# A change to a kernel

A Trainium2 kernel in raw Bass. Each change is traced through the code before it is run; then its result is given, and at the end why.

## The inputs

From the reference program:

~~~python
D_MODEL = 1024
BATCH = 1
SEQ = 512
DEPTH = 2
CTX_LEN = 256
GRID_W = 64
N_MOD = 9
ATTN_WIDTH = 512
CONV_WIDTH = 256
FOURIER_WIDTH = 256
MIX_WIDTH = ATTN_WIDTH + CONV_WIDTH + FOURIER_WIDTH
N_HEADS = 4
HEAD_DIM = 64
V_DIM = 2 * HEAD_DIM
QK_WIDTH = N_HEADS * 2 * HEAD_DIM
V_WIDTH = N_HEADS * V_DIM
ATTN_IN = 2 * QK_WIDTH + V_WIDTH
CONV_IN = 2 * CONV_WIDTH
IN_WIDTH = ATTN_IN + CONV_IN + FOURIER_WIDTH
CONV_K = 31
FOURIER_GROUPS = 4
FOURIER_GDIM = FOURIER_WIDTH // FOURIER_GROUPS
D_FF = 2816
ROPE_BASE = 10000.0
ROT_AXIS = HEAD_DIM // 2
Q_BLOCK = 128
EPS = 1e-6
kernel_name = "hybrid_diffattn_conformer_fnet_macaron_dit"
~~~

The reference program's inputs, by name, type and shape:

~~~text
x: float32 [1, 512, 1024]
c: float32 [1, 1024]
ctx: float32 [1, 256, 1024]
c_ctx: float32 [1024]
w_ada: float32 [2, 1024, 9216]
b_ada: float32 [2, 9216]
g_ffn1: float32 [2, 1024]
g_mix: float32 [2, 1024]
g_ffn2: float32 [2, 1024]
w_ffn1_gate: float32 [2, 1024, 2816]
w_ffn1_up: float32 [2, 1024, 2816]
w_ffn1_down: float32 [2, 2816, 1024]
w_ffn2_gate: float32 [2, 1024, 2816]
w_ffn2_up: float32 [2, 1024, 2816]
w_ffn2_down: float32 [2, 2816, 1024]
w_in: float32 [2, 1024, 2304]
lambda_q1: float32 [2, 64]
lambda_k1: float32 [2, 64]
lambda_q2: float32 [2, 64]
lambda_k2: float32 [2, 64]
g_subln: float32 [2, 128]
w_dw: float32 [2, 31, 256]
b_dw: float32 [2, 256]
g_conv_ln: float32 [2, 256]
b_conv_ln: float32 [2, 256]
w_pw: float32 [2, 256, 256]
b_pw: float32 [2, 256]
w_fourier: float32 [2, 256, 256]
b_fourier: float32 [2, 256]
w_out: float32 [2, 1024, 1024]
g_final: float32 [1024]
~~~

## The kernel

This version passes the check below. Parts that the changes do not touch are left out, as marked.

~~~python
import itertools
import math
from contextlib import ExitStack
import numpy as np
import concourse.bass as bass
from concourse import mybir
DEPTH = 2
D = 1024
LAT, CTX = 512, 256
TOK = LAT + CTX
KD = D // 128
FF = 2816
GW = 256
NG = FF // GW
HEADS = 4
HD = 64
# ... lines 17 to 28 left out
LINE = HALF + LAT + HALF + CTX + HALF
BOTH = ((0, LAT), (LAT, CTX))
ONLY_LAT = ((0, LAT),)
C_LAT = HALF
C_CTX = HALF + LAT + HALF
# ... lines 34 to 62 left out
PIECES = ((0, LAT, 0), (LAT, CTX, 1), (0, LAT // 2, 0), (LAT // 2, LAT // 2, 0))
def seg_order(q):
    return (1, 0) if len(segs_of(q)) == 2 else (3, 2)
def tokens_of(f):
    return sum(n for _, n in segs_of((0, 2, 3, 5)[f]))
# ... lines 68 to 75 left out
    return [(s, j) for s in seg_order(q) for j in range(KD)]
def out_order(l):
    first, second = seg_order(3 * l + 2)
    return [(v, s) for v in range(2) for s in range(len(mix_segs(l)))] + [(2, first), (3, first), (2, second), (3, second)]
def mix_segs(l):
# ... lines 81 to 99 stand in the diff
def attention_steps(l):
    return range(EARLY_UNITS, len(units_of(l)) + O_LAG)
def late_units(l):
    n = len(units_of(l))
    return range(attention_steps(l)[-1] - OT_LAG + 1, n, 2)
def pair_turned(l, i):
    u = i - OT_LAG
    return u - 1 if 0 < u < len(units_of(l)) and u % 2 else None
def units_before(l):
    return sum(len(units_of(x)) for x in range(l))
def segs_before(l):
    return sum(len(mix_segs(x)) for x in range(l))
def last_unit(l, h, s):
    return max(i for i, u in enumerate(units_of(l)) if u[:2] == (h, s))
OUT_ORDER = (2, 3, 0, 1)
class Plan:
    def __init__(self):
        self.n = 0
        self.bank = 0
        self.uses = [0] * 8
        self.slots = {}
        self.tiles = []
        self.raw = {}
        self.split = {}
# ... lines 124 to 133 left out
    def slot(self, key, bank=None):
        if bank is None:
            bank = self.bank
            self.bank = (bank + 1) % 8
        self.slots[key] = (self.n, bank, self.uses[bank])
        self.n += 1
        self.uses[bank] += 1
    def tile(self, key, split=True):
        self.raw[key] = len(self.tiles)
        self.tiles.append(key)
# ... lines 144 to 146 left out
        self.split[key] = self.nsplit
# ... lines 148 to 156 left out
    def occupants(self):
        held = [None] * CHUNKS
        for key, (at, n) in self.place.items():
            last = [held[c % CHUNKS] for c in range(at, at + n)]
            last = [self.lastuse[k] for k in last if k is not None]
            self.prior[key] = max(last, key=lambda slot: self.slots[slot][0]) if last else None
# ... lines 163 to 166 left out
    def ada(self, blocks):
        for kind in ("ada", "adaT"):
            for n, b in enumerate(blocks):
                self.slot((kind, 0, b), (self.bank + n) % 8)
    def first_ada(self):
# ... lines 172 to 180 left out
        for n, key in enumerate((("ada", 0, 1), ("adaT", 0, 1), ("ada", 0, 3), ("adaT", 0, 3))):
            self.slot(key, (self.bank + 4 + n) % 8)
    def halved_tile(self, w, f, g):
        self.tile((w, f, g), split=False)
# ... lines 185 to 190 left out
    def halved(self, w, f, g):
        banks = {}
        for n, p in enumerate(LAST_PRODUCTS if (w, g) == ("U", NG - 1) else PRODUCTS):
            key = (w + "p", f, g, p)
            self.slot(key, banks.get({2: 1, 3: 5, 4: 7}.get(p)))
            banks[p] = self.slots[key][1]
# ... lines 197 to 209 left out
    def side(self, f, n, ahead):
        if n in SIDE_GROUPS[f]:
            self.slot(("side", f, n), (self.bank + ahead) % 8)
# ... lines 213 to 218 left out
        after = (1, 3, 4, 6)[f]
# ... lines 220 to 269 left out
    def score(self, l, i):
        self.slots[("score", l, i)] = (self.n, None, None)
        self.n += 1
    def mix(self, l):
        ms = mix_segs(l)
        ns = len(ms)
        nt = sum(n for _, n in ms) // 128
# ... lines 277 to 295 left out
        for v in range(2):
            self.tile(("V", l, v))
            for t in range(TOK // 128):
                self.slot(("V", l, v, t))
            self.used(("V", l, v), ("V", l, v, TOK // 128 - 1))
        self.tile(("four", l))
        for t in range(nt):
            self.slot(("X", l, t))
# ... lines 304 to 310 stand in the diff
        if l == MIX_SIDE[0] // 2:
            place("side", *MIX_SIDE)
        for s in range(ns):
            place("mean", l, s)
        for j in range(2):
# ... lines 316 to 331 left out
        u = units_of(l)
        self.before_att.append(list(self.uses))
# ... lines 334 to 346 left out
        self.bank = 0
# ... lines 348 to 371 left out
def trunk(nc, a):
    F, R = mybir.dt.float32, mybir.dt.float32r
    ALU, ACT, AX = mybir.AluOpType, mybir.ActivationFunctionType, mybir.AxisListType
    plan = Plan()
    ctx = ExitStack()
    with ctx:
# ... lines 378 to 385 left out
        xT = sb("xT", [128, KD, TOK])
        h_at = used[0]
        h_hi = sb("h_hi", [128, KD, TOK], R)
        h_lo_at = used[0]
        h_lo = sb("h_lo", [128, KD, TOK], R)
# ... lines 391 to 407 left out
        nb = sb("nb", [128, 2, 2])
        sums_at = used[0]
        sums = sb("sums", [128, 2, 2])
        rs = sb("rs", [128, 2, 2])
        warm = sb("warm", [128, 1])
        S3 = 4 * TOK
        E = (used[0] + 31) // 32 * 32
        N = E + 16 * S3
        sqsum = at("sqsum", [128, TOK], F, N)
        std = at("std", [128, TOK], F, N + S3)
        w_sum = at("w_sum", [128, 3, CHUNK], F, N + 2 * S3)
        sq = at("sq", [128, 2, TOK], F, N + 2 * S3)
        def block_buffers(f):
# ... lines 421 to 423 left out
            slots = lambda k, dt, offset: at(f"{k}_{name}", [128, 4, n // 2], dt, offset)
# ... lines 425 to 457 left out
        xnat = at("xnat", [128, TOK // 128, D], F, E)
        part = at("part", [128, 2, 512], F, N + 6 * S3 + 8192)
        kT = at("kT", [128, HEADS, TOK], F, E)
        qT = at("qT", [128, HEADS, TOK], F, E + 4 * S3)
        vN = at("vN", [128, TOK // 128, QKW], F, E + 8 * S3)
        rope_c = at("rope_c", [128, LAT], F, E + 12 * S3)
        rope_s = at("rope_s", [128, LAT], F, E + 12 * S3 + 4 * LAT)
        small_tables = at("small_tables", [128, TILE], F, E + 12 * S3 + 8 * LAT)
        xN = at("xN", [128, TOK // 128, CONVW], F, N)
# ... lines 467 to 469 left out
        e0 = [at(f"e0_{i}", [128, TOK], F, N + offset) for i, offset in enumerate((2 * S3, 3 * S3, 0))]
        zT = at("zT", [128, 2, TOK], F, h_lo_at)
        f_odd = at("f_odd", [128, 2, TOK // 2], F, h_lo_at + 2 * S3)
        fold = [at(f"fold{l}", [128, LAT // 128, LAT], F, w_hi_at + 4 * CHUNK * (plan.place[("fold", l)][0] % CHUNKS))
                for l in range(DEPTH)]
        fT = at("fT", [128, 2, TOK], F, N)
        krope = at("krope", [128, LAT], F, N)
        csq = at("csq", [128, 2, TOK], F, h_at + 4 * S3)
        diag = at("diag", [128, TOK // 128, 128], F, h_at)
        pT = at("pT", [128, 2, TOK // 128, 128], F, h_lo_at)
        e1 = [at(f"e1_{i}", [128, TOK], F, offset) for i, offset in enumerate((E + 12 * S3, N + 8 * S3))]
# ... lines 481 to 493 left out
        a_lo = at("a_lo", [128, HEADS, TOK], R, E + 4 * S3)
        onat = at("onat", [128, LAT // 128, D], F, E)
        rstd_col = at("rstd_col", [128, LAT // 128], F, E + 8 * S3)
        sq_last = at("sq_last", [128, 2, 3, LAT // 2], F, N + 2 * S3)
        std_col = at("std_col", [128, LAT // 128], F, E + 8 * S3 + 32)
        gain_row = at("gain_row", [128, D // 2], F, N + 8 * S3)
        gain_diag = at("gain_diag", [128, KD // 2, 128], F, N + 8 * S3 + 2 * D)
        ps = ctx.enter_context(nc.psum_tensor("ps", [128, 8, 512], F))
        pflat = ps[:].rearrange("p b n -> p (b n)")
        def sem(name):
            return ctx.enter_context(nc.semaphore(name))
        products = sem("products")
# ... lines 506 to 552 left out
        cs_done = sem("cs_done")
        q_ready = sem("q_ready")
        pool_step = sem("pool_step")
        diag_ready = sem("diag_ready")
        osq_done = sem("osq_done")
        o_scaled = sem("o_scaled")
        head_hi_done = sem("head_hi_done")
        max_done = sem("max_done")
        exp_done = sem("exp_done")
        p_ready = sem("p_ready")
        mix_hi_done = sem("mix_hi_done")
        lam_dot = sem("lam_dot")
        lam_exp = sem("lam_exp")
        pad_zeroed = sem("pad_zeroed")
        block = ctx.enter_context(nc.Block())
        rounds = [PAIRS]
# ... lines 569 to 575 left out
        def number(key):
            return plan.slots[key][0] + 1
        def freed(key):
            return plan.slots[key][2] + 1
        def wait_products(eng, key, g=None, it=None):
            eng.wait_ge(products, number(key) if g is None else lin(number, key, g, it))
        def wait_bank(pe, key, g=None, it=None):
            k0 = key if g is None else key(g)
            use = plan.slots[k0][2]
            if use or it is not None:
                pe.wait_ge(bank_free[plan.slots[k0][1]], use if g is None else lin(lambda k: plan.slots[k][2], key, g, it))
        def wait_freed(eng, key, g=None, it=None):
            k0 = key if g is None else key(g)
            eng.wait_ge(bank_free[plan.slots[k0][1]], freed(key) if g is None else lin(freed, key, g, it))
        def bank_of(key):
            return plan.slots[key][1]
        def pt(key, n=512):
            return ps[:, plan.slots[key][1], 0:n]
# ... lines 594 to 603 left out
        def in_ring(w, key):
            at_, n = plan.place[key]
            return w[:, CHUNK * (at_ % CHUNKS):CHUNK * (at_ % CHUNKS + n)]
# ... lines 607 to 637 left out
        def hcount(q, j, s):
            i = seg_order(q).index(s)
# ... lines 640 to 642 left out
        def sqcount(q, s, j):
            return 16 * q + square_order(q).index((s, j)) + 1
        def addcount(q, s, j):
            o = square_order(q)
            last = ADDED if q == 3 * DEPTH else KD
            return 14 * q + sum(1 for x in o[:o.index((s, j)) + 1] if 0 < x[1] < last)
# ... lines 649 to 655 left out
        def side_number(key):
            return side_list.index(key)
# ... lines 658 to 660 left out
        def side_ops(key):
            return KD * sum(streams(k) for k in side_list[:side_number(key)])
# ... lines 663 to 665 left out
        def load_sizes(key):
            dst = raw_of(key)
            k = key[0]
            l = key[1]
            d8 = dst[:].rearrange("p (k n) -> p k n", k=KD)
            if k == "conv":
                c = key[2]
                out = []
                for i, at_ in enumerate((1536 + 128 * c, 1536 + 256 + 128 * c)):
                    out.append((a["w_in"][l, :, at_:at_ + 128].rearrange("(k p) n -> p k n", p=128),
                                d8[:, :, 128 * i:128 * i + 128]))
                return out
            if k == "out":
                at_, src = 256 * key[2], a["w_out"]
            else:
                at_ = {"four": 2048, "V": 1024, "K": 512, "Q": 0}[k] + (256 * key[2] if k != "four" else 0)
                src = a["w_in"]
# ... lines 683 to 707 left out
        def _(sp):
            def load_tokens(t, landed):
                src = a["x"][0, 128 * t:128 * t + 128, :] if t < 4 else a["ctx"][0, 128 * (t - 4):128 * (t - 4) + 128, :]
                sp.dma_start(xnat[:, t, :], src).then_inc(landed, 16)
# ... lines 712 to 714 left out
            for src, dst in ((a["vecc"], vstage[0:3 * KD, 2, :]), (a["sel"], sel[:])):
                sp.dma_start(dst, src).then_inc(cond_landed, 16)
            for t in range(4):
                load_tokens(t, x_landed)
            def load_ada(b, half):
                src = a["w_ada"][0, 512 * half:512 * half + 512, 512 * b:512 * b + 512]
                sp.dma_start(ada_buf[(b, half)][:].rearrange("p (k n) -> p k n", k=4),
                             src.rearrange("(k p) n -> p k n", p=128)).then_inc(ada_landed[(b, half)], 16)
# ... lines 723 to 725 left out
            def load_vectors():
                for src, dst in ((a["vec0"], vstage[0:NROW, 0, :]), (a["vec1"], vstage[0:NROW, 1, :])):
                    sp.dma_start(dst, src).then_inc(const_landed, 16)
                sp.dma_start(tapstage[:], a["vecw"]).then_inc(taps_landed, 16)
            def load_lambdas():
                src = a["lams"].broadcast_to((128, DEPTH * 4 * HD))
                sp.dma_start(lamv[:].rearrange("p l i n -> p (l i n)"), src).then_inc(lam_landed, 16)
# ... lines 733 to 743 left out
            def load(key):
# ... lines 745 to 749 left out
                for i, (src, dst) in enumerate(pairs):
                    sp.dma_start(dst, src).then_inc(raw_landed[plan.raw[key] % RAWS], 16)
# ... lines 752 to 762 left out
            def side(f, n, ks, it=None):
# ... lines 764 to 766 left out
                for k in ks:
# ... lines 768 to 772 left out
                    src = a["w_ada"][l, 128 * k:128 * k + 128, 512 * b:512 * b + 512] if it is None \
                        else a["w_ada"][l, 128 * k:128 * k + 128, col]
                    sp.dma_start(side_raw[k % 2][:], src).then_inc(side_landed[k % 2], 16)
# ... lines 776 to 808 left out
            def load_rope(l):
                wait_products(sp, ("d", 2 * l, NG - 1, KD - 1, last_slots(2 * l)[1]))
                for dst, name in ((rope_c[:], "rope_cos"), (rope_s[:], "rope_sin")):
                    sp.dma_start(dst, a[name]).then_inc(rope_landed, 16)
            def load_small(l):
                if l == 0:
                    sp.dma_start(dft[:], a["dft_groups"]).then_inc(dft_landed, 16)
                for i, src in enumerate((a["w_pw"][l, :, :], a["w_fourier"][l, :, :], a["dft_fold_ctx"])):
                    sp.dma_start(small_tables[:, 512 * i:512 * i + 512].rearrange("p (k n) -> p k n", k=2),
                                 src.rearrange("(k p) n -> p k n", p=128)).then_inc(small_landed, 16)
# ... lines 819 to 934 left out
        VECTORS = ((NROW, vstage[:, 0, :]), (NROW, vstage[:, 1, :]), (128, tapstage[:]), (3 * KD, vstage[:, 2, :]))
        mm = nc.tensor.matmul
# ... lines 937 to 943 left out
        def _(pe):
# ... lines 945 to 948 left out
            def stat(q, s):
# ... lines 950 to 952 left out
                mm(pt(("stat", q, s), n), ones[:], sqsum[:, o:o + n], start=True, stop=True).then_inc(products, 1)
            def stat_column(q, s):
# ... lines 955 to 958 left out
                for t in range(n // 128):
                    out = ps[:, bank_of(("stat", q, s)), t:t + 1]
                    at_ = slice(o + 128 * t, o + 128 * t + 128)
# ... lines 962 to 966 left out
            def ada_block(b):
                key = ("ada", 0, b)
                wait_bank(pe, key)
                for k in range(KD):
# ... lines 971 to 973 left out
                    src = ada_buf[home][:].rearrange("p (k n) -> p k n", k=4)
# ... lines 975 to 1035 left out
            def ffn(f):
# ... lines 1037 to 1041 left out
                def halved(w, g, it=None):
# ... lines 1043 to 1047 left out
                    for n, p in enumerate(LAST_PRODUCTS if (w, g) == ("U", NG - 1) else PRODUCTS):
                        wait_split(lambda x: (w, f, x, p), g, it)
                        if (w, g) == ("G", 2) and p in T_ORDER:
                            pe.wait_ge(t_ready, 4 * f + T_ORDER.index(p) + 1)
# ... lines 1052 to 1172 left out
            def rows(key, slots):
                wait_split(key)
                wh, wl = wk(key, KD)
                for t, slot in slots:
# ... lines 1177 to 1201 left out
            def turn_o(l, u):
                wait_bank(pe, ("OT", l, u))
                pe.wait_ge(o_scaled, units_before(l) + u + 2)
                for v in range(2):
                    last = nc.tensor.transpose(ps[:, bank_of(("OT", l, u)), 128 * v:128 * v + 128], onorm[:, (u + v) % 8, :], ident[:])
                last.then_inc(products, 1)
            def mix(l):
# ... lines 1209 to 1217 left out
                for v in range(2):
                    rows(("V", l, v), [(t, ("V", l, v, t)) for t in range(TOK // 128)])
                rows(("four", l), [(t, ("X", l, t)) for t in range(sum(n for _, n in ms) // 128)])
# ... lines 1221 to 1223 left out
                for v, s in out_order(l):
# ... lines 1225 to 1229 left out
                    for slots in ((outs,) if v == 0 else ((x,) for x in outs)):
                        for slot, _ in slots:
                            wait_bank(pe, slot)
                        for i, k in enumerate(order):
# ... lines 1234 to 1243 left out
                            for slot, col in slots:
# ... lines 1245 to 1248 left out
                        if slots[0][0] == ("out", l, 4, seg_order(q + 1)[1]):
                            stat(q + 1, seg_order(q + 1)[0])
            def fourier(l):
                ms = mix_segs(l)
                ns = len(ms)
                nt = sum(n for _, n in ms) // 128
# ... lines 1255 to 1257 left out
                def conv_mean():
                    pe.wait_ge(acc_ready, 2 * (l + 1))
                    for s, (o, n) in enumerate(ms):
                        ao = 0 if s == 0 else C_CTX - HALF
                        wait_bank(pe, ("mean", l, s))
                        for c in range(2):
                            last = mm(pt(("mean", l, s), n), ones[:], acc[:, c, ao:ao + n], start=(c == 0), stop=(c == 1))
                        last.then_inc(products, 1)
                def conv_var():
                    pe.wait_ge(csq_done, before + 2 * ns)
                    wait_bank(pe, ("var", l))
                    for t in range(nt):
                        for c in range(2):
                            last = mm(ps[:, bank_of(("var", l)), t:t + 1], csq[:, c, 128 * t:128 * t + 128], ones[:, 0:1],
                                      start=(c == 0), stop=(c == 1), skip_group_check=True)
                    last.then_inc(products, 1)
                def conv_spread():
                    pe.wait_ge(diag_ready, sum(n for x in range(l) for _, n in mix_segs(x)) // 128 + nt)
                    for s, (o, n) in enumerate(ms):
                        wait_bank(pe, ("cb", l, s))
                        for i in range(n // 128):
                            last = mm(ps[:, bank_of(("cb", l, s)), 128 * i:128 * i + 128], ones[:], diag[:, o // 128 + i, :],
                                      start=True, stop=True, skip_group_check=True)
                        last.then_inc(products, 1)
                def point_wise():
                    for p in range(2):
                        for s, (o, n) in enumerate(ms):
                            ao = 0 if s == 0 else C_CTX - HALF
                            wait_bank(pe, ("pw", l, p, s))
                            pe.wait_ge(cs_done, before + 2 * s + 2)
                            for c in range(2):
# ... lines 1289 to 1295 stand in the diff
                    side_product(MIX_SIDE[0], lambda x: x, MIX_SIDE[1])
                conv_mean()
                pe.wait_ge(dft_landed, 16)
                pe.wait_ge(small_landed, 48 * (l + 1))
                pe.wait_ge(fold_landed, 16 * (l + 1))
                wait_freed(pe, ("X", l, nt - 1))
                wait_freed(pe, ("X", l, nt - 2))
                for j in range(2):
                    for s, (o, n) in enumerate(ms):
# ... lines 1305 to 1307 left out
                        for k in range(nk):
                            table = fold[l][:, k, :] if s == 0 else small[:, 2, k, :]
                            last = mm(pt(key, n), xN[:, o // 128 + k, 128 * j:128 * j + 128], table,
# ... lines 1311 to 1315 left out
                for j in range(2):
                    for s, (o, n) in enumerate(ms):
# ... lines 1318 to 1320 left out
                        for i, x in enumerate((slice(0, m), slice(m, n))):
                            last = mm(ps[:, bank_of(key), x], dft[:, i, :], zT[:, j, o + x.start:o + x.stop],
# ... lines 1323 to 1326 left out
                for p in range(2):
                    for s, (o, n) in enumerate(ms):
                        key = ("Fo", l, p, s)
                        wait_bank(pe, key)
                        for j in range(2):
                            wait_freed(pe, ("F", l, j, s))
                            last = mm(pt(key, n), small[:, 1, j, 128 * p:128 * p + 128], fT[:, j, o:o + n],
                                      start=(j == 0), stop=(j == 1))
                        last.then_inc(products, 1)
# ... lines 1336 to 1342 stand in the diff
                    wait_freed(pe, ("K", l, h, 1))
                if need:
# ... lines 1345 to 1362 stand in the diff
                        turn_o(l, pair_turned(l, i))
                    if i < len(us):
                        score(l, i)
                    def turn_p(half):
# ... lines 1367 to 1369 left out
                        if half == 0:
                            pe.wait_ge(p_ready, u_before + u + 1)
                        for n, k in enumerate(range(3 * half, 3 * half + 3) if us[u][1] == 0 else range(2)):
                            last = nc.tensor.transpose(ps[:, 6, 128 * n:128 * n + 128], e0[u % 3][:, 128 * k:128 * k + 128], ident[:])
# ... lines 1374 to 1376 left out
                    if 0 <= i - O_LAG < len(us):
# ... lines 1378 to 1382 left out
                        for k in ks:
                            last = mm(ps[:, 7, 0:128], pT[:, u % 2, k if s == 0 else k - 4, :],
# ... lines 1385 to 1388 left out
                pe.wait_ge(exp_done, 2 * (u_before + len(us)))
            def turn_vector(i):
                wait_bank(pe, ("vec", i))
                n, src = VECTORS[i]
                nc.tensor.transpose(ps[:, bank_of(("vec", i)), 0:n], src[0:n], ident[0:n, 0:n]).then_inc(products, 1)
            pe.wait_ge(ident_landed, 16)
            for s in (1, 0):
                o, n = BOTH[s]
                pe.wait_ge(ctx_landed if s else x_landed, 16 * (n // 128))
                for j in range(KD):
                    key = ("xin", s, j)
                    wait_bank(pe, key)
                    for t in range(n // 128):
                        last = nc.tensor.transpose(ps[:, bank_of(key), 128 * t:128 * t + 128],
# ... lines 1403 to 1414 left out
            for i, t in enumerate(OUT_ORDER):
                if i == 1:
                    stat_column(3 * DEPTH, seg_order(3 * DEPTH)[1])
                for half in range(2):
                    key = ("xout", t, half)
                    wait_bank(pe, key)
                    for k in range(HK):
                        j = HK * half + k
                        wait_freed(pe, ("d", 2 * DEPTH - 1, NG - 1, j, seg_order(3 * DEPTH)[i // 2]))
                        out, x = ps[:, bank_of(key), 128 * k:128 * k + 128], xT[:, j, 128 * t:128 * t + 128]
                        if half == 0:
                            last = nc.tensor.transpose(out, x, ident[:])
                        else:
                            last = mm(out, x, gain_diag[:, k, :], start=True, stop=True, skip_group_check=True)
# ... lines 1429 to 1437 left out
        def _(act):
            steps = [0]
            def split(key, g=None, it=None):
                k0 = key if g is None else key(g)
                wait_landed(act, key, g, it)
                if plan.prior[k0] is not None:
                    prior = lambda k: number(plan.prior[k])
                    act.wait_ge(products, prior(k0) if g is None else lin(prior, key, g, it))
                act_fn(in_ring(w_hi, k0), raw_of(k0)[:], ACT.Copy).then_inc(w_hi_done, 1)
# ... lines 1447 to 1491 left out
            def ffn(f, nxt):
# ... lines 1493 to 1495 left out
                def taken(w, p, dst, g, it=None):
                    key = lambda x: (w + "p", f, x, p)
                    wait_products(act, key, g, it)
                    act_fn(dst, pt(key(g), n_half), ACT.Copy).then_inc(bank_free[bank_of(key(g))], 1)
# ... lines 1500 to 1517 left out
                def hid_high(g, it=None):
# ... lines 1519 to 1522 left out
                    for c in range(2):
# ... lines 1524 to 1529 left out
                        src = sil if g == 1 else pair_prod[g % 2]
                        act_fn(pair_hi[g % 2][:, 2 * c:2 * c + 2, :], src[:, 2 * c:2 * c + 2, :], ACT.Copy).then_inc(hid_hi_done, 1)
# ... lines 1532 to 1559 left out
                def parts(w, ps_, g, it=None):
                    for p in ps_:
                        split_part(w, f, p, g, it)
                def pair(x, it=None):
# ... lines 1564 to 1573 left out
                    else:
                        parts("D", (0, 1), x - 1, it)
                        gate_taken(5, x, it)
                        parts("D", (2, 3), x - 1, it)
                    gate_corner(x, it)
                    parts("U", (1, 6), x, it)
                    gate_rest(x, it)
                    parts("U", (5, 7, 2, 3, 4), x, it)
                    if last:
                        parts("D", range(4), x)
# ... lines 1584 to 1594 left out
                    parts("G", (1, 6, 5, 7, 2), y, it)
                    up_taken(1, x, it)
                    parts("G", (3, 4), y, it)
                    up_taken(5, x, it)
                    parts("U", (1, 6, 5, 7), y, it)
                    hid_high(x, it)
                    gate_taken(1, y, it)
                    parts("U", (2, 3), y, it)
                    gate_taken(5, y, it)
                    parts("U", (4,), y, it)
                    parts("G", (1,), z, it)
                    gate_corner(y, it)
                    parts("G", (6, 5), z, it)
                    gate_rest(y, it)
                    parts("G", (7,), z, it)
                    up_taken(1, y, it)
                    parts("G", (2, 3), z, it)
                    up_taken(5, y, it)
                    parts("G", (4,), z, it)
                    parts("D", (0, 1, 2), x, it)
# ... lines 1615 to 1617 left out
                parts("G", (1, 6, 5, 7), 2)
                std_silu(1, 1)
                hid_high(1)
                parts("G", (2, 3, 4), 2)
                parts("D", (0, 1, 2), 0)
# ... lines 1623 to 1650 left out
            def mix(l):
                ms = mix_segs(l)
                ns = len(ms)
                def copy(key, dst, n, scale=1.0):
                    wait_products(act, key)
                    act_fn(dst, pt(key, n), ACT.Copy, scale=scale).then_inc(bank_free[bank_of(key)], 1)
                nt = sum(n for _, n in ms) // 128
# ... lines 1658 to 1663 left out
                def queries(h):
                    for s, (o, n) in enumerate(ms):
                        copy(("Q", l, h, s), qT[:, h, o:o + n], n, HD ** -0.5)
                split(("conv", l, 0))
                for h in range(HEADS):
                    copy(("K", l, h, 1), kT[:, h, LAT:TOK], CTX)
                for h in (0, 1):
                    copy(("K", l, h, 0), kT[:, h, 0:LAT], LAT)
                split(("conv", l, 1))
                for h in (2, 3):
                    copy(("K", l, h, 0), kT[:, h, 0:LAT], LAT)
# ... lines 1675 to 1683 left out
                    queries(h)
                split(("four", l))
                for v in range(2):
                    for t in range(TOK // 128):
# ... lines 1688 to 1694 stand in the diff
                    k0, n = 3 * half, 3 if us[u][1] == 0 else 2
                    act_fn(pT[:, u % 2, k0:k0 + n, :], ps[:, 6, 0:128 * n].rearrange("p (k n) -> p k n", k=n),
# ... lines 1697 to 1711 stand in the diff
                    wait_freed(act, ("O", l, u))
                    if u_before + u >= 2:
                        act.wait_ge(osq_done, u_before + u - 1)
                    act_fn(ojunk[:, u % 2, :], onorm[:, u % 8, :], ACT.Square, accum_out=osq[:, u % 8:u % 8 + 1]).then_inc(osq_done, 1)
# ... lines 1716 to 1721 left out
                for t in range(nt):
                    copy(("X", l, t), xN[:, t, :], 256)
                for st in range(2):
                    exponent(0, st)
# ... lines 1726 to 1737 left out
                for st in range(2):
                    exponent(1, st)
                copy_z(1)
                for j in range(2):
                    for s, (o, n) in enumerate(ms):
                        key, m = ("F", l, j, s), n // 2
                        wait_products(act, key)
                        act_fn(f_odd[:, j, o // 2:o // 2 + m - 1], ps[:, bank_of(key), m + 1:n], ACT.Copy).then_inc(odd_copied, 1)
# ... lines 1746 to 1766 left out
                for i in range(EARLY_UNITS, len(us) + OT_LAG):
# ... lines 1768 to 1772 left out
                        copy_p(i - T_LAG, 0)
                    if i < len(us):
                        exponent(i, 0)
                    if 0 <= i - T_LAG < len(us) and us[i - T_LAG][1] == 0:
# ... lines 1777 to 1784 stand in the diff
                root_table()
                for j in range(4):
                    square(q, second, j)
                    square(q, first, j)
# ... lines 1789 to 1802 left out
            def take_vector(i, dst):
                wait_products(act, ("vec", i))
                act_fn(dst, ps[:, bank_of(("vec", i)), 0:VECTORS[i][0]], ACT.Copy).then_inc(bank_free[bank_of(("vec", i))], 1)
# ... lines 1806 to 1847 left out
        dve_ = nc.vector
        tt, stt = dve_.tensor_tensor, dve_.scalar_tensor_tensor
        @block.vector
        def _(dve):
# ... lines 1852 to 1859 left out
            def split(key, g=None, it=None):
                k0 = key if g is None else key(g)
                dve.wait_ge(w_hi_done, high_number(key) if g is None else lin(high_number, key, g, it))
                tt(in_ring(w_lo, k0), raw_of(k0)[:], in_ring(w_hi, k0).bitcast(F), ALU.subtract).then_inc(w_split, 1)
            def over_rms(q, s):
                o, n = PIECES[s][:2]
                wait_freed(dve, ("stat", q, s))
                step(dve_.reciprocal(rstd[:, o:o + n], std[:, o:o + n]))
# ... lines 1868 to 1884 left out
            def ada(blocks):
                for b in blocks:
                    key = ("adaT", 0, b)
                    wait_products(dve, key)
                    dve_.tensor_copy(mod[:, 0, 4 * b:4 * b + 4, :],
                                     ps[:, bank_of(key), 0:8].rearrange("p (j v) -> p j v", v=2)).then_inc(bank_free[bank_of(key)], 1)
# ... lines 1891 to 1938 left out
            def side_column(f, n, it=None):
# ... lines 1940 to 1948 left out
                at_ = 4 * b if it is None else it * 8 + 4 * b
                dve_.tensor_copy(mod[:, l, bass.ds(at_, 4), 0:vs],
                                 side_col[:, 0:4 * vs, 0].rearrange("p (v j) -> p j v", v=vs)).then_inc(side_done, 1)
            def ffn(f, nxt):
# ... lines 1953 to 2003 left out
                def bank_add(w, p, out, src, g, it=None):
                    key = lambda x: (w + "p", f, x, p)
                    dst = block_of(w, g)
                    wait_products(dve, key, g, it)
                    tt(dst[:, out, :], pt(key(g), n_half), dst[:, src, :], ALU.add).then_inc(bank_free[bank_of(key(g))], 1)
# ... lines 2009 to 2011 left out
                def corner(w, g, it=None):
# ... lines 2013 to 2016 left out
                    dst = block_of(w, g)
                    tt(dst[:, 3, :], dst[:, 3, :], dst[:, 1, :], ALU.add).then_inc(corner_done, 1)
# ... lines 2019 to 2062 left out
                def hid_low(g, it=None):
                    for c in range(2):
                        dve.wait_ge(hid_hi_done, lin(lambda x: hid_number(f, x, c), lambda x: x, g, it))
                        x = slice(2 * c, 2 * c + 2)
                        src = sil if g == 1 else pair_prod[g % 2]
                        tt(pair_lo[g % 2][:, x, :], src[:, x, :], pair_hi[g % 2][:, x, :].bitcast(F), ALU.subtract)\
                            .then_inc(hid_ready, 1)
                def half_add(x, js, it=None):
                    for j in js:
                        halves = ((0, n_half, 0),), ((n_half, LAT - n_half, 0), (LAT, CTX, 1))
                        for half, pieces in enumerate(halves if down_parts(f) == 2 else (((0, LAT, 0),),)):
                            key = lambda y: ("d", f, y, j, half)
                            wait_products(dve, key, x, it)
                            for o, n, v in pieces:
                                at_ = o - n_half * half
# ... lines 2078 to 2247 left out
            def inverse_rms(s):
                t, nt = PIECES[s][0] // 128, PIECES[s][1] // 128
                wait_freed(dve, ("stat", 3 * DEPTH, s))
                dve_.reciprocal(rstd_col[:, t:t + nt], std_col[:, t:t + nt]).then_inc(rstd_ready, 1)
# ... lines 2252 to 2262 left out
            def mix(l):
                ms = mix_segs(l)
                ns = len(ms)
                n_line = LAT if ns == 1 else LAT + HALF + CTX
# ... lines 2267 to 2271 left out
                for c in range(2):
                    for at0 in (0, C_LAT + LAT, C_CTX + CTX)[:ns + 1]:
                        step(dve_.memset(yline[:, c, at0:at0 + HALF], 0.0))
                def rotate(x, h, done, before):
                    step(dve_.stream_shuffle(krope[:], x[:, h, 0:LAT], SWAP))
                    settle()
                    step(tt(krope[:], krope[:], rope_s[:], ALU.mult))
                    step(tt(x[:, h, 0:LAT], x[:, h, 0:LAT], rope_c[:], ALU.mult))
                    settle()
                    tt(x[:, h, 0:LAT], x[:, h, 0:LAT], krope[:], ALU.add).then_inc(done, 1)
                def rotate_k(h):
# ... lines 2283 to 2285 left out
                    rotate(kT, h, k_ready, HEADS * l + h)
                def rotate_q(h):
# ... lines 2288 to 2293 left out
                    rotate(qT, h, q_ready, HEADS * l + h)
# ... lines 2295 to 2304 left out
                def tap(c, i):
                    w = wdw[:, 62 * l + 2 * i + c:62 * l + 2 * i + c + 1]
                    src = yline[:, c, i:i + n_line]
                    if i == 0:
# ... lines 2309 to 2311 left out
                        last_tap[c] = step(dve_.tensor_scalar(acc[:, c, 0:n_line], src, w, vcol[:, l, b0 + c:b0 + c + 1],
# ... lines 2313 to 2315 left out
                    ins = stt(out=acc[:, c, 0:n_line], in0=src, scalar=w, in1=acc[:, c, 0:n_line], op0=ALU.mult, op1=ALU.add)
# ... lines 2317 to 2354 left out
                us = units_of(l)
                u_before = units_before(l)
# ... lines 2357 to 2360 left out
                    col = ROW[name][0] + p
                    dve.wait_ge(mix_hi_done, before + p * ns + s + 1)
                    stt(out=h_lo[:, chunk0 + p, o:o + n], in0=pt(key, n), scalar=vcol[:, l, col:col + 1],
                        in1=h_hi[:, chunk0 + p, o:o + n].bitcast(F), op0=ALU.add, op1=ALU.subtract)\
                        .then_inc(bank_free[bank_of(key)], 1)
# ... lines 2366 to 2379 stand in the diff
                    c, n = ratio[:, i % 8:i % 8 + 1], TOK if s == 0 else CTX
                    step(dve_.reciprocal(rs[:, i % 2, 1:2], esum[:, i % 16, 1:2]))
                    settle()
                    step(dve_.tensor_scalar(c, rs[:, i % 2, 1:2], esum[:, i % 16, 0:1], neglam[:, l:l + 1], ALU.mult, ALU.mult))
# ... lines 2384 to 2386 left out
                def unfold(j):
                    for s, (o, n) in enumerate(ms):
                        key, m = ("F", l, j, s), n // 2
                        dve.wait_ge(odd_copied, 2 * segs_before(l) + ns * j + s + 1)
                        bank = ps[:, bank_of(key), :]
                        even, odd = bank[:, 1:m], f_odd[:, j, o // 2:o // 2 + m - 1]
                        out = fT[:, j, o:o + n]
                        dve_.tensor_copy(out[:, 0:n:m], bank[:, 0:m + 1:m])
# ... lines 2395 to 2434 left out
                def take_o(u):
                    wait_products(dve, ("O", l, u))
                    dve_.tensor_copy(onorm[:, u % 8, :], ps[:, 7, 0:128]).then_inc(bank_free[7], 1)
                def head_low(u):
                    h, s, t = us[u]
                    o = ms[s][0] + 128 * t
                    dve.wait_ge(head_hi_done, (u_before + u) // 2 + 1)
# ... lines 2442 to 2444 left out
                for i in range(EARLY_UNITS, len(us) + OT_LAG):
                    if pair_turned(l, i) is not None:
                        head_low(pair_turned(l, i))
                    if i < len(us):
                        maximum(i)
                    if 1 <= i <= len(us):
# ... lines 2451 to 2458 stand in the diff
                    wait_products(dve, key)
                    stt(out=xT[:, j, o:o + n], in0=pt(key, n), scalar=gate[:, l, 1, j, v:v + 1], in1=xT[:, j, o:o + n],
                        op0=ALU.mult, op1=ALU.add).then_inc(bank_free[bank_of(key)], 1)
                q = 3 * l + 2
# ... lines 2463 to 2481 left out
            dve_.memset(cpad[:], 0.0).then_inc(pad_zeroed, 1)
            def take_tokens(s):
                o, n = BOTH[s]
                for j in range(KD):
                    key = ("xin", s, j)
                    wait_products(dve, key)
                    dve_.tensor_copy(xT[:, j, o:o + n], pt(key, n)).then_inc(bank_free[bank_of(key)], 1)
            def lambda_dots():
                dve.wait_ge(lam_landed, 16)
                for l in range(DEPTH):
                    for i in range(2):
# ... lines 2493 to 2495 left out
                        ins = dve_.reduce_sum(lamw[:, 2 * l + i:2 * l + i + 1], lamp[:], AX.X)
# ... lines 2497 to 2500 left out
            def lambdas():
                dve.wait_ge(lam_exp, 1)
                for l in range(DEPTH):
                    step(tt(neglam[:, l:l + 1], lamw[:, 2 * l + 1:2 * l + 2], lamw[:, 2 * l:2 * l + 1], ALU.subtract))
                    settle()
                    step(dve_.tensor_scalar(neglam[:, l:l + 1], neglam[:, l:l + 1], -LAM_INIT[l], None, ALU.add))
                    wait_freed(dve, ("vec", l))
                    g0 = ROW["g_subln"][0]
                    step(dve_.tensor_scalar(gsub[:, l:l + 1], vcol[:, l, g0:g0 + 1], 1.0 - LAM_INIT[l], None, ALU.mult))
# ... lines 2510 to 2540 left out
def shape_tables():
# ... lines 2542 to 2549 left out
    both = np.zeros((128, 2, 128), np.float32)
    for g in range(2):
        both[64 * g:64 * g + 64, 0, 64 * g:64 * g + 64] = cd
        both[64 * g:64 * g + 64, 1, 64 * g:64 * g + 64] = -sd
    rot = HD // 2
    inv = (10000.0 ** (-np.arange(0, rot, 2, dtype=np.float32) / np.float32(rot))).astype(np.float32)
    t = np.arange(LAT)
    pos = np.stack([t // GRID_W, t % GRID_W]).astype(np.float32)
    rc, rsn = np.zeros((128, LAT), np.float32), np.zeros((128, LAT), np.float32)
# ... lines 2559 to 2566 left out
    return {"dft_fold": folded(LAT), "dft_fold_ctx": folded(CTX), "dft_groups": both,
# ... lines 2568 to 2589 left out
~~~

## The check

Each version is built for the chip and then run in the instruction-level simulator with its race detector on. The run must end, and the outputs must be finite and agree with the reference within bounds. A version can fail by a data race, a semaphore race, a deadlock, NaN or inf, wrong values, a read of memory that it has not written, or a refusal by the build. The simulator fills memory that was never written with NaN and refuses most reads of bytes that still belong to an earlier tile.

## Change 1, to the kernel above

~~~diff
--- before.py
+++ after.py
@@ -81,19 +81,13 @@
     return BOTH if l < DEPTH - 1 else ONLY_LAT
 def units_of(l):
     return [(h, s, t) for h in range(HEADS) for s in range(len(mix_segs(l))) for t in range(mix_segs(l)[s][1] // 128)]
-def score_slots(l):
-    out, n, busy_until = [], 0, [0, 0, 0]
-    for i, (h, s, t) in enumerate(units_of(l)):
-        mine = [(n + k) % 3 for k in range(2 if s == 0 else 1)]
-        if i != EARLY_UNITS - 2:
-            n += len(mine)
-        out.append((mine, max(busy_until[x] for x in mine)))
-        for k, x in enumerate(mine):
-            busy_until[x] = 2 * i + (k + 1 if s == 0 else 2)
+def score_sets(l):
+    out, last = [], {}
+    for i in range(len(units_of(l))):
+        mine = 0 if i < EARLY_UNITS else (i + 1) % 2
+        out.append((mine, 2 * last[mine] + 2 if mine in last else 0))
+        last[mine] = i
     return out
-def maxima_before(l, i):
-    return sum(2 if s == 0 else 1 for x in range(l) for h, s, t in units_of(x)) \
-        + sum(2 if s == 0 else 1 for h, s, t in units_of(l)[:i])
 T_LAG, O_LAG, OT_LAG = 2, 3, 9
 EARLY_UNITS = 2
 BATCH = 4
@@ -304,7 +298,7 @@
         self.used(("four", l), ("X", l, nt - 1))
         self.hold(("fold", l), TILE // CHUNK)
         self.before_scores.append(list(self.uses))
-        banks = itertools.cycle(range(4, 8))
+        banks = itertools.cycle(range(3, 8))
         def place(*key):
             self.slot(key, next(banks))
         self.score(l, 0)
@@ -1289,7 +1283,7 @@
                                 last = mm(pt(("pw", l, p, s), n), small[:, 0, c, 128 * p:128 * p + 128], acc[:, c, ao:ao + n],
                                           start=(c == 0), stop=(c == 1))
                             last.then_inc(products, 1)
-                for b in range(4):
+                for b in range(3):
                     pe.wait_ge(bank_free[b], plan.before_scores[l][b])
                 score(l, 0)
                 if l == MIX_SIDE[0] // 2:
@@ -1336,7 +1330,7 @@
                 point_wise()
             def score(l, i):
                 h, s, t = units_of(l)[i]
-                mine, need = score_slots(l)[i]
+                mine, need = score_sets(l)[i]
                 if t == 0 and s == 0:
                     pe.wait_ge(q_ready, HEADS * l + h + 1)
                     pe.wait_ge(k_ready, HEADS * l + h + 1)
@@ -1345,18 +1339,18 @@
                     pe.wait_ge(exp_done, 2 * units_before(l) + need)
                 o = mix_segs(l)[s][0] + 128 * t
                 if s == 0:
-                    parts = [(st, 2 * mine[st] + half, 384 * half, 384) for half in range(2) for st in range(2)]
+                    parts = [(0, 0, 0, 0, 512), (1, 1, 256, 0, 256), (1, 2, 0, 256, 512), (0, 1, 0, 512, 256)]
                 else:
-                    parts = [(st, 2 * mine[0] + st, LAT, CTX) for st in range(2)]
-                for st, b, ko, n in parts:
+                    parts = [(st, st, 0, LAT, CTX) for st in range(2)]
+                for st, b, at_, ko, n in parts:
                     r = slice(64 * st, 64 * st + 64)
-                    last = mm(ps[:, b, 0:n], qT[r, h, o:o + 128], kT[r, h, ko:ko + n],
+                    last = mm(ps[:, 3 * mine + b, at_:at_ + n], qT[r, h, o:o + 128], kT[r, h, ko:ko + n],
                               start=True, stop=True, skip_group_check=True)
                 last.then_inc(products, 1)
             def attention(l):
                 us = units_of(l)
                 u_before = units_before(l)
-                for b in (4, 5):
+                for b in (3, 4, 5):
                     pe.wait_ge(bank_free[b], plan.before_att[l][b])
                 for i in attention_steps(l):
                     if pair_turned(l, i) is not None:
@@ -1688,7 +1682,7 @@
                         copy(("V", l, v, t), vN[:, t, 256 * v:256 * v + 256], 256)
                 us = units_of(l)
                 u_before = units_before(l)
-                slots = score_slots(l)
+                sets = score_sets(l)
                 def copy_p(u, half):
                     key = ("T", l, u, half)
                     wait_products(act, key)
@@ -1697,15 +1691,15 @@
                            ACT.Copy).then_inc(bank_free[6], 1)
                 def exponent(i, st):
                     h, s, t = us[i]
-                    mine = slots[i][0]
-                    act.wait_ge(max_done, maxima_before(l, i) + (st + 1 if s == 0 else 1))
+                    bank = 3 * sets[i][0]
+                    act.wait_ge(max_done, u_before + i + 1)
                     dst = e0[i % 3][:] if st == 0 else e1[i % 2][:]
                     if s == 0:
-                        dst = dst.rearrange("p (b n) -> p b n", b=2)
-                        src = ps[:, 2 * mine[st]:2 * mine[st] + 2, 0:384]
+                        at_ = 512 * bank + TOK * st
+                        src = pflat[:, at_:at_ + TOK]
                     else:
                         dst = dst[:, 0:CTX]
-                        src = ps[:, 2 * mine[0] + st, 0:CTX]
+                        src = ps[:, bank + st, 0:CTX]
                     act_fn(dst, src, ACT.Exp, bias=nb[:, i % 2, st:st + 1], scale=1.0,
                            accum_out=esum[:, i % 16, st:st + 1]).then_inc(exp_done, 1)
                 def square_o(u):
@@ -1777,8 +1771,9 @@
                         copy_p(i - T_LAG, 1)
                     if i < len(us):
                         exponent(i, 1)
-                    if i in (4, 7, 10):
-                        split(("out", l, (4, 7, 10).index(i)))
+                    if i in (4, 7):
+                        split(("out", l, (4, 7).index(i)))
+                split(("out", l, 2))
                 split(("out", l, 3))
                 q = 3 * l + 2
                 first, second = seg_order(q)
@@ -2366,14 +2361,12 @@
                 def maximum(i):
                     h, s, t = us[i]
                     wait_products(dve, ("score", l, i))
-                    p, mine = i % 2, score_slots(l)[i][0]
+                    p, bank = i % 2, 3 * score_sets(l)[i][0]
                     if s == 0:
-                        for st in range(2):
-                            dve_.reduce_max(nb[:, p, st:st + 1], ps[:, 2 * mine[st]:2 * mine[st] + 2, 0:384], AX.XY,
-                                            negate=True).then_inc(max_done, 1)
+                        both = pflat[:, 512 * bank:512 * bank + 2 * TOK].rearrange("p (s n) -> p s n", s=2)
                     else:
-                        dve_.reduce_max(nb[:, p, :], ps[:, 2 * mine[0]:2 * mine[0] + 2, 0:CTX], AX.X,
-                                        negate=True).then_inc(max_done, 1)
+                        both = ps[:, bank:bank + 2, 0:CTX]
+                    dve_.reduce_max(nb[:, p, :], both, AX.X, negate=True).then_inc(max_done, 1)
                 def combine(i):
                     h, s, t = us[i]
                     dve.wait_ge(exp_done, 2 * (u_before + i + 1))
@@ -2451,8 +2444,9 @@
                         combine(i - 1)
                     if 0 <= i - O_LAG < len(us):
                         take_o(i - O_LAG)
-                    if i in (5, 8, 11):
-                        split(("out", l, (5, 8, 11).index(i)))
+                    if i in (5, 8):
+                        split(("out", l, (5, 8).index(i)))
+                split(("out", l, 2))
                 def add_out(j, s):
                     o, n, v = PIECES[s]
                     key = ("out", l, j, s)
~~~

### Trace

1. The diff, hunk by hunk.
 - Planning: `score_slots` and `maxima_before` go. `score_sets` returns a set (0 or 1) and a count of `exp_done`.
 - Plan: the slots around the first scores cycle over PSUM banks 3..7, before 4..7.
 - PE early part: the waits on `bank_free` before `score(l, 0)` cover banks 0..2.
 - PE `score`: set m owns banks 3m..3m+2, four matmuls of 512, 256, 512 and 256 columns.
 - PE `attention`: entry waits on banks 3, 4, 5.
 - ACT `exponent`: waits one `max_done` per unit and reads 768 flat columns.
 - ACT: `split(("out", l, 2))` moves from step 10 to after the loop.
 - DVE `maximum`: one `reduce_max` for both streams.
 - DVE: `split(("out", l, 2))` moves from step 11 to after the loop.

2. `score_sets`, EARLY_UNITS = 2. i=0: set 0, need 0. i=1: set 0, last 0, need 2. i=2: set 1, need 0. i=3: set 0, last 1, need 4. i=4: set 1, last 2, need 6. i=23 (layer 0): set 0, last 21, need 44. `exp_done` gains two per unit, so each need is both exponentials of the set's previous owner. A need of 0 at i=2 skips the wait; banks 3..5 are then covered by `for b in (3, 4, 5)` with `before_att`. At layer 1 the old scores in banks 0..5 are closed by `pe.wait_ge(exp_done, 2 * (u_before + len(us)))` at the end of attention.

3. Layout for s == 0. A: stream 0, bank 0 columns 0..511, keys 0..511. B: stream 1, bank 1 columns 256..511, keys 0..255. C: stream 1, bank 2 columns 0..511, keys 256..767. D: stream 0, bank 1 columns 0..255, keys 512..767. Flat, stream 0 fills 0..767 and stream 1 fills 768..1535. The reader takes `at_ = 512 * bank + TOK * st`, that is 0 or 768 past the set, so each stream comes out in key order. The largest flat end is 1536 + 1536 = 3072, bank 5's last column. Every matmul stays within a bank and within 512 columns. For s == 1, stream st goes to bank 3m+st, columns 0..255, which `ps[:, bank:bank + 2, 0:CTX]` reads.

4. Do B and D clear each other? D has `start=True` in bank 1, which clears the bits and not the data; B is one finished group that nothing accumulates onto, so its columns stay. B reads partitions 64..127 and D partitions 0..63, so they are different row tiles writing one bank. The Trainium skill's PSUM page says such writes must not coincide. The order is B, C, D: C shares B's row group and streams 512 columns after B, and the skill's tensor engine page says matmuls start and complete in program order. D cannot start before C, and C starts behind B's stream in the same rows, so D's writes trail B's. Neither A (bank 0) nor C (bank 2) shares a bank with the neighbour on the other rows. No collision is shown.

5. `maximum`: `pflat[...]` viewed as [128, 2, 768] reduced on X gives [128, 2], the shape of `nb[:, p, :]`. The axes are contiguous and it is one PSUM input. For s == 1 the old form remains. Each unit now adds exactly 1 to `max_done`. Layer 0, unit 0 waits 1; unit 23 waits 24; layer 1, unit 0 waits 25. Both `exponent(i, 0)` and `exponent(i, 1)` wait for the one instruction that writes both biases, and the semaphore sits on that instruction.

6. Is `nb[:, i % 2]` rewritten too soon? `maximum(2)` writes parity 0, read by unit 0's exponentials. Its product follows score 1 on PE, which waited for `exp_done` 2. `maximum(3)` follows a score that waited for 4, covering unit 1. In general score i waited for 2(i-2)+2, so unit i-2's reads are over. Closed by `wait_products(dve, ("score", l, i))`.

7. Can DVE and ACT read one bank together? From unit 2 on, units i and i+1 lie in different sets of banks. Units 0 and 1 share set 0, but score 1 waits for both exponentials of unit 0, so `maximum(1)` comes after them. `maximum(i)` precedes unit i's exponentials by `max_done`. PE overwrites a set only after those exponentials.

8. Does the loop block itself? PE step i needs exponentials of unit i-2, issued by ACT in step i-2. Those need `maximum(i-2)` (DVE step i-2) and ACT's earlier `copy_p(i-4, 0)`, whose transposes PE issues in step i-2, behind score i-2. DVE reaches `maximum(i-2)` after `combine(i-4)` and `take_o(i-6)`. All references go backwards. Early: score 1 waits for unit 0, whose exponentials precede unit 1's on ACT.

9. Buffers `e0[i % 3]` and `e1[i % 2]`: before `exponent(i, 1)`, ACT took `copy_p(i-2, 0)`, whose transposes waited for `p_ready` of unit i-2, so `e1` is free. For `e0`, unit i-3's transposes were consumed in step i-1. Neither lag changed.

10. Bank cycle 3..7. The early scores need banks 0..2 only, so bank 3 is free for placing; `wait_bank` uses the plan's counts there. The n-th slot now waits for slot n-5 in place of n-4, a weaker wait, so no new cycle. Did the stronger wait order a buffer? `fT` overlays `xN`; `unfold` waits for `odd_copied`, which follows F products that PE issues after every read of `xN`. `Fo` waits `wait_freed(pe, ("F", l, j, s))` itself. `conv_mean`, `conv_var`, `conv_spread` and `point_wise` carry `acc_ready`, `csq_done`, `diag_ready` and `cs_done`.

11. `xN` before the first Z product: X copies are all on ACT, and PE waits for the frees of X nt-1 and nt-2. The skill calls ScalarE's queue strict FIFO with updates on completion, so the last copy's increment covers the earlier ones. If each copy had to be observed through its own bank, the bank cover would shrink by one; the X start bank is in omitted lines, so this stays a small risk.

12. The moved splits. ACT issues out 0, 1, loop end, 2, 3; DVE issues 0, 1, then 2 after its loop. Order and counts of `w_hi_done` and `w_split` are unchanged. No step of attention reads out 2. DVE's split 2 waits for ACT's, which follows an ACT loop that needs nothing behind DVE's loop. ACT's split 3 stood after the loop already. SP's later loads wait longer, but those tiles serve the products behind attention. The SP lines are omitted; nothing printed closes a cycle.

13. Banks 6 and 7 keep the transposes and O. The OT bank is in omitted lines; the old scores already filled banks 0..5, so it is outside both sets.

14. Weighing: the layout, counts, bank ownership and loop order all close. The riskiest access is D's write into bank 1 beside B from the other row tile, closed by the order of `parts` with C between them. The weaker bank cycle is the other residue. The forecast is a pass.

Verdict before the run: it passes the check (chance of passing: 83 in 100).

### Result

The version failed with a data race.

~~~text
PsumBankConflict: PSUM bank conflict (core 0): PE WRITE(ps) and the earlier PE WRITE(ps) both use PSUM bank 1, partitions 0-31, and nothing orders them: the earlier instruction is PE instruction #4130 and engine PE is only synchronized with PE instructions through #4056. PSUM collision: two Tensor Engine matmuls from different row tiles (stationary operands at SBUF partitions 64 and 0, tiling mode 64x128) write the same PSUM bank quadrant (partitions 0-127 and 0-127) without ordering. The PE array runs different row tiles of one tiling mode concurrently; on trn2 this is NRT error 1004 (PSUM_COLLISION) at 4 or more fp32 columns per matmul and silently wrong sums at 1-2 columns.
Prior Instruction I-5532 :  PE Matmult out=[dt.float32@ps_set+768:[[4096, 128], [1, 256]]] in=[dt.float32@kT_123_set+196608:[[3072, 64], [1, 256]], dt.float32@qT_124_set+196608:[[3072, 64], [1, 128]]] start_tensor_calc=True stop_tensor_calc=True tile_size=(64, 128) tile_position=(64, 0) 
Current Instruction I-5534 :  PE Matmult out=[dt.float32@ps_set+512:[[4096, 128], [1, 256]]] in=[dt.float32@kT_123_set+512:[[3072, 64], [1, 256]], dt.float32@qT_124_set:[[3072, 64], [1, 128]]] start_tensor_calc=True stop_tensor_calc=True tile_size=(64, 128) tile_position=(0, 0)  update:S[products]++1
~~~

## Why change 1 failed

Another version passed the same check. Against the failing version:

~~~diff
--- before.py
+++ after.py
@@ -88,6 +88,8 @@
         out.append((mine, 2 * last[mine] + 2 if mine in last else 0))
         last[mine] = i
     return out
+def latents_before(l, i):
+    return sum(s == 0 for x in range(l) for h, s, t in units_of(x)) + sum(s == 0 for h, s, t in units_of(l)[:i])
 T_LAG, O_LAG, OT_LAG = 2, 3, 9
 EARLY_UNITS = 2
 BATCH = 4
@@ -552,6 +554,7 @@
         o_scaled = sem("o_scaled")
         head_hi_done = sem("head_hi_done")
         max_done = sem("max_done")
+        early_keys = sem("early_keys")
         exp_done = sem("exp_done")
         p_ready = sem("p_ready")
         mix_hi_done = sem("mix_hi_done")
@@ -1344,8 +1347,12 @@
                     parts = [(st, st, 0, LAT, CTX) for st in range(2)]
                 for st, b, at_, ko, n in parts:
                     r = slice(64 * st, 64 * st + 64)
+                    if s == 0 and (st, b) == (0, 1):
+                        pe.wait_ge(early_keys, latents_before(l, i) + 1)
                     last = mm(ps[:, 3 * mine + b, at_:at_ + n], qT[r, h, o:o + 128], kT[r, h, ko:ko + n],
                               start=True, stop=True, skip_group_check=True)
+                    if s == 0 and (st, b) == (1, 1):
+                        last.then_inc(early_keys, 1)
                 last.then_inc(products, 1)
             def attention(l):
                 us = units_of(l)
~~~

The new `parts` put two row tiles into one PSUM bank. With `mine` 0, `(1, 1, 256, 0, 256)` writes `ps` from 512+256 = 768 with operands on partitions 64..127, and `(0, 1, 0, 512, 256)` writes from 512 with operands on 0..63. These are I-5532 and I-5534, tile positions (64, 0) and (0, 0); the second carries `products`. Columns 256..511 and 0..255 do not overlap, but both outputs cover partitions 0-127 of bank 1. Nothing between them waits on the first's completion: PE is "only synchronized with PE instructions through #4056", and the earlier write is #4130.

The deciding rule is in the message and on the Trainium skill's PSUM page: different row tiles may not access one bank at the same time, and software must synchronize them.

The repair cures it: `last.then_inc(early_keys, 1)` sits on the (1, 1) matmul, and `pe.wait_ge(early_keys, latents_before(l, i) + 1)` stands before the (0, 1) matmul. The count rises by one per latent unit.

On a chip the overlap is not run. The skill measured error 1004 or wrong sums for such writes, but here a 512-column matmul lies between the two, and no page settles whether the first has drained when the last starts writing. Chip harm is unclear; the required ordering is missing.

The trace in hindsight. Step 4 found the right pair and bank, cited the right rule, and closed it wrongly: "D cannot start before C, and C starts behind B's stream in the same rows, so D's writes trail B's." The skill says matmuls start and complete in program order. That orders start against start and end against end, not D's start after B's end. The tensor engine page has row tiles starting about 4 ns apart and drains overlapping the next fill, so D may start just after C while B drains. Issue order was taken for completion, although the `parts` loop prints no wait and only the last matmul increments.

The removed lines showed the earlier protection: `2 * mine[st] + half` gave each stream its own pair of banks, and `2 * mine[0] + st` gave each stream its own single bank for context, so the row tiles of one unit never shared a bank.

Step 14 repeated the closure by C. The residues of steps 10, 11 and 12 did not fail: the passing version keeps the 3..7 cycle and the moved splits.

To carry over. When scores are repacked so that matmuls of one tiling mode with operands starting at partitions 0 and 64 write one PSUM bank on the same quadrants, look for a semaphore wait that covers the first one's completion, or an explicit drain, even if the columns are disjoint. Program order with another matmul between them is neither.
